# A change to a kernel

A Trainium2 kernel in Tile. Each change is traced through the code before it is run; then its result is given, and at the end why.

## The inputs

From the reference program:

~~~python
D_MODEL = 1024
BATCH = 1
SEQ = 1024
DEPTH = 2
N_META = 16
HEAD_DIM = 64
A_Q_HEADS = D_MODEL // HEAD_DIM
A_KV_HEADS = A_Q_HEADS // 4
IDX_HEADS = 8
IDX_DIM = 64
B_HEADS = D_MODEL // HEAD_DIM
D_FF = 4 * D_MODEL
BLOCK = 128
TOPK_MAX = 256
ROPE_THETA = 10000.0
EPS = 1e-6
N_A = DEPTH // 2
N_B = DEPTH - N_A
A_Q_W = A_Q_HEADS * HEAD_DIM
A_KV_W = A_KV_HEADS * HEAD_DIM
IDX_Q_W = IDX_HEADS * IDX_DIM
A_SPLITS = (A_Q_W, A_Q_W + A_KV_W, A_Q_W + 2 * A_KV_W,
            A_Q_W + 2 * A_KV_W + IDX_Q_W, A_Q_W + 2 * A_KV_W + IDX_Q_W + IDX_DIM)
A_IN_W = A_SPLITS[-1] + IDX_HEADS
B_W = B_HEADS * HEAD_DIM
KV_IN_W = 2 * B_W + B_HEADS
kernel_name = "yoco_dsa_fox_hybrid"
_drawn_inputs = setup_inputs
def setup_inputs(seed: int = 0) -> dict:
    key = jax.random.key(seed)
    ks = jax.random.split(key, 18)
    def dense(k, shape, fan_in, scale=1.0):
        return jax.random.normal(k, shape, jnp.float32) * (scale * fan_in ** -0.5)
    def gain(k, shape):
        return 1.0 + 0.02 * jax.random.normal(k, shape, jnp.float32)
    kv_kv = dense(ks[11], (D_MODEL, 2 * B_W), D_MODEL)
    kv_f = dense(ks[17], (D_MODEL, B_HEADS), D_MODEL, 0.25)
    return {
        "x": jax.random.normal(ks[0], (BATCH, SEQ, D_MODEL), jnp.float32),
        "meta_tokens": jax.random.normal(ks[1], (N_META, D_MODEL), jnp.float32),
        "attn_norm": gain(ks[2], (DEPTH, D_MODEL)),
        "mlp_norm": gain(ks[3], (DEPTH, D_MODEL)),
        "mlp_w1": dense(ks[4], (DEPTH, D_MODEL, D_FF), D_MODEL),
        "mlp_w2": dense(ks[5], (DEPTH, D_FF, D_MODEL), D_FF),
        "a_w_in": dense(ks[6], (N_A, D_MODEL, A_IN_W), D_MODEL),
        "a_q_gain": gain(ks[7], (N_A, HEAD_DIM)),
        "a_k_gain": gain(ks[8], (N_A, HEAD_DIM)),
        "a_w_out": dense(ks[9], (N_A, A_Q_W, D_MODEL), A_Q_W),
        "kv_norm": gain(ks[10], (D_MODEL,)),
        "kv_w": jnp.concatenate([kv_kv, kv_f], axis=1),
        "kv_f_bias": jax.random.uniform(ks[12], (B_HEADS,), jnp.float32, 1.0, 4.0),
        "kv_k_gain": gain(ks[13], (HEAD_DIM,)),
        "b_w_q": dense(ks[14], (N_B, D_MODEL, B_W), D_MODEL),
        "b_q_gain": gain(ks[15], (N_B, HEAD_DIM)),
        "b_w_out": dense(ks[16], (N_B, B_W, D_MODEL), B_W),
    }
def setup_inputs(seed=0):
    import zlib
    import numpy as np
    out = dict(_drawn_inputs(seed))
    spreads = {}
    factors = {'attn_norm': 3.578,
     'a_q_gain': 8.0,
     'a_k_gain': 8.0,
     'kv_norm': 8.0,
     'kv_k_gain': 8.0,
     'b_q_gain': 8.0}
    for name, (base, spread) in spreads.items():
        noise = np.random.default_rng([zlib.crc32(name.encode()), seed]).standard_normal(out[name].shape)
        drawn = base * np.exp(spread * noise) if base else spread * noise
        out[name] = __import__('jax').numpy.asarray(drawn.astype(out[name].dtype))
    for name, factor in factors.items():
        out[name] = (out[name] * factor).astype(out[name].dtype)
    return out
~~~

## The kernel

This version passes the check below. Parts that the changes do not touch are left out, as marked.

~~~python
import math
from contextlib import ExitStack
from itertools import islice
import concourse.bass as bass
import concourse.tile as tile
from concourse import mybir
from concourse.masks import make_identity
from concourse._compat import with_exitstack
F32 = mybir.dt.float32
F32R = mybir.dt.float32r
I32 = mybir.dt.int32
AF = mybir.ActivationFunctionType
OP = mybir.AluOpType
PSUM = bass.MemoryType.PSUM
P = 128
D = 1024
NK = D // P
SEQ = 1024
NMETA = 16
T = SEQ + NMETA
NB = SEQ // P
NW = NB + 1
HD = 64
AH = 16
AG = 4
IH = 8
FF = 4096
TOPK = 256
EPS = 1e-6
NEG = -1.0e30
FAR = -3.0e38
BIG = 2.0 ** 100
QW, KW = 1024, 256
CH_A = ((0, 348), (348, 346), (694, 346))
CH_Q = ((NMETA, 342), (NMETA + 342, 342), (NMETA + 684, 340))
CH_B = ((NMETA, 512), (NMETA + 512, 512))
CH_V = ((0, NMETA + 256), (NMETA + 256, 256), (NMETA + 512, 256), (NMETA + 768, 256))
SQW = 348
LOOKB = 2
PACE = 1.0
LAGB = (6, 3)
FILLS = (5, 10, 7, 8)
BPB = (2, 2, 1, 1, 2, 2, 1, 1)
L = [NMETA + P * (b + 1) for b in range(NB)]
SC_OFF = {}
_o = 0
for _b in range(1, NB):
    SC_OFF[_b] = _o
    _o += L[_b]
SC_W = _o
WIN = [(0, NMETA)] + [(NMETA + P * b, P) for b in range(NB)]
ACT_SET = (2, 3, 5, 6)
LAG = 2
def chunks_of(n):
    parts = -(-n // 512)
    size = -(-n // parts)
    size += size % 2
    out, s = [], 0
    while s < n:
        out.append((s, min(size, n - s)))
        s += size
    return out
@with_exitstack
def trunk(ctx: ExitStack, tc: tile.TileContext, x, meta_tokens, attn_norm, mlp_norm, mlp_w1, mlp_w2,
# ... lines 65 to 70 left out
    cst = ctx.enter_context(tc.tile_pool(name="cst", bufs=1))
    ps = ctx.enter_context(tc.tile_pool(name="ps", bufs=1, space=PSUM))
    wp = ctx.enter_context(tc.tile_pool(name="wp", bufs=2))
    big = ctx.enter_context(tc.tile_pool(name="big", bufs=1))
    n_ps = [0]
    def bank(tag="ps"):
        n_ps[0] += 1
        return ps.tile([P, 512], F32, tag=tag, name=f"ps{n_ps[0]}", bufs={"ps": 4, "pt": 3, "po": 1}[tag])
    nc.scalar.preload_act_table_set("natural_log_exp_and_others")
    ident = cst.tile([P, P], F32, name="ident")
    make_identity(nc, ident)
    sel = cst.tile([P, P], F32, name="sel")
# ... lines 83 to 85 left out
    sel2 = cst.tile([P, 2], F32, name="sel2")
# ... lines 87 to 89 left out
    ones = cst.tile([P, P], F32, name="ones")
    nc.vector.memset(ones, 1.0 / D)
    eps = cst.tile([P, 1], F32, name="eps")
    nc.vector.memset(eps, EPS)
    gains = cst.tile([P, 6], F32, name="gains")
    for i, g in enumerate((a_q_gain[0], a_k_gain[0], kv_k_gain, b_q_gain[0])):
        for half in range(2):
            nc.sync.dma_start(gains[HD * half:HD * half + HD, i:i + 1], g.rearrange("(p o) -> p o", o=1))
    G_AQ, G_AK, G_BK, G_BQ = (gains[:, i:i + 1] for i in range(4))
    ng = cst.tile([P, 4, NK], F32, name="ng")
    for i, g in enumerate((mlp_norm[0], mlp_norm[1], kv_norm, attn_norm[1])):
        nc.sync.dma_start(ng[:, i, :], g.rearrange("(k p) -> p k", p=P), allow_slow_non_contiguous=True)
    def copy(dst, src, scale=1.0):
        nc.scalar.activation(dst, src, AF.Copy, scale=scale)
    def f32(ap):
        return ap.bitcast(F32)
    def split(hi, lo, src, pool=False):
        copy(hi, src)
        (nc.gpsimd if pool else nc.vector).tensor_tensor(lo, src, f32(hi), OP.subtract)
    n_w = [0]
    def w_tiles():
        n_w[0] += 1
        i = n_w[0]
        return (wp.tile([P, NK, P], F32, tag="wr", name=f"wr{i}"), wp.tile([P, NK, P], F32R, tag="wh", name=f"wh{i}"),
                wp.tile([P, NK, P], F32R, tag="wl", name=f"wl{i}"))
    def weights(w, c0, n, r0=0, gain=None, pool=False):
        raw, wh, wl = w_tiles()
        nc.sync.dma_start(raw[:, :, 0:n], w[r0:r0 + D, c0:c0 + n].rearrange("(k p) m -> p k m", p=P))
        if gain is not None:
            nc.gpsimd.tensor_tensor(raw[:, :, 0:n], raw[:, :, 0:n],
                                    gain.rearrange("p (k o) -> p k o", o=1).to_broadcast([P, NK, n]), OP.mult)
        split(wh[:, :, 0:n], wl[:, :, 0:n], raw[:, :, 0:n], pool)
        return wh, wl
    def wide_weights(w, c0, gain=None):
        out_ = []
        for half in range(2):
            raw, wh, wl = (t.rearrange("p k m -> p (k m)").rearrange("p (k m) -> p k m", k=NK // 2) for t in w_tiles())
            nc.sync.dma_start(raw, w[half * 512:half * 512 + 512, c0:c0 + 256].rearrange("(k p) m -> p k m", p=P))
            if gain is not None:
                g = gain[:, 4 * half:4 * half + 4]
                nc.gpsimd.tensor_tensor(raw, raw, g.rearrange("p (k o) -> p k o", o=1).to_broadcast([P, NK // 2, 256]),
                                        OP.mult)
            split(wh, wl, raw)
            out_.append((wh, wl))
        return out_
    def gemm(w, c0, n, xh, xl, chunks, evac, r0=0, gain=None, pool=False):
        wh, wl = weights(w, c0, n, r0, gain, pool)
        outs = [bank("pt" if n_w[0] % 2 else "ps") for _ in chunks]
        for k in range(NK):
            for j, (a, b) in enumerate(((wh, xh), (wh, xl), (wl, xh))):
                for o, (s, m) in zip(outs, chunks):
                    nc.tensor.matmul(o[0:n, 0:m], a[:, k, 0:n], b[:, k, s:s + m],
                                     start=(k == 0 and j == 0), stop=(k == NK - 1 and j == 2))
            if k == NK - 1:
                evac([(o, s, m) for o, (s, m) in zip(outs, chunks)])
            yield
    def gemm_c(w, c0, n, xh, xl, chunks, evac, gain=None, pool=False, fine=False):
        wh, wl = weights(w, c0, n, 0, gain, pool)
        post = None
        for s, m in chunks:
            o = bank()
            for k in range(NK):
                for j, (a, b) in enumerate(((wh, xh), (wh, xl), (wl, xh))):
                    nc.tensor.matmul(o[0:n, 0:m], a[:, k, 0:n], b[:, k, s:s + m],
                                     start=(k == 0 and j == 0), stop=(k == NK - 1 and j == 2))
                if fine and k in (2, 5):
                    if post is not None:
                        post()
                        post = None
                    yield
            if post is not None:
                post()
            post = evac(o, s, m)
            yield
        if post is not None:
            post()
    def gemm_v(w, c0, xh, xl, evac, gain=None):
        ws = wide_weights(w, c0, gain)
        for t, (t0, n) in enumerate(WIN):
            o = bank()
            for half, (wh, wl) in enumerate(ws):
                for k in range(NK // 2):
                    for j, (a, b) in enumerate(((xh, wh), (xl, wh), (xh, wl))):
                        nc.tensor.matmul(o[:, 0:256], a[:, 4 * half + k, t0:t0 + P], b[:, k, :],
                                         start=(half == 0 and k == 0 and j == 0),
                                         stop=(half == 1 and k == NK // 2 - 1 and j == 2))
            evac(t, n, o)
            yield
    def weave(*gs):
        live = [[g[0], g[1], 0, g[2] if len(g) > 2 else 1.0] for g in gs]
        while live:
            x = min(live, key=lambda q: (q[2] + 0.5) / q[1] * q[3])
            if next(x[0], "end") == "end":
                live.remove(x)
            x[2] += 1
    def run(g):
        for _ in g:
            pass
    def pump(g, n):
        for _ in range(n):
            if next(g, "end") == "end":
                return False
        return True
    def chain(*gs):
        for g in gs:
            yield from g
    def alternate(a, b):
        live = True
        while live:
            live = False
            for g in (a, b):
                if next(g, "end") != "end":
                    live = True
                    yield
    def merge(a, na, b, nb):
        live = True
        while live:
            live = pump(a, na) | pump(b, nb)
    def newton(y, v, y2):
        nc.vector.scalar_tensor_tensor(y2, v, -0.5 * EPS, y2, OP.add, OP.mult)
        nc.vector.scalar_tensor_tensor(y, y2, 1.5, y, OP.add, OP.mult)
    def rsqrt_small(v, y, y2):
        nc.scalar.activation(y2, v, AF.Ln)
        nc.scalar.activation(y, y2, AF.Exp, scale=-0.5)
        nc.vector.tensor_tensor(y2, y, y, OP.mult)
        nc.vector.tensor_tensor(y2, y2, v, OP.mult)
        nc.vector.tensor_scalar(y2, y2, -0.5, 1.5, OP.mult, OP.add)
        nc.vector.tensor_tensor(y, y, y2, OP.mult)
    n_hn = [0]
    HW_ = 348
    def head_norm(hp, o, s, m, gain, dst, sqt, nb, ee=None):
        n_hn[0] += 1
        i = n_hn[0]
        src = o[:, 0:m]
        sq = sqt[:, 0:m]
        nc.scalar.activation(sq, src, AF.Square)
        return lambda: head_norm_rest(hp, i, src, sq, s, m, gain, dst, nb, ee)
    def head_norm_rest(hp, i, src, sq, s, m, gain, dst, nb, ee):
# ... lines 228 to 230 left out
        ln = hp.tile([P, HW_], F32, tag="ln", name=f"ln{i}", bufs=1)[:, 0:m]
        y = hp.tile([P, HW_], F32, tag="y", name=f"y{i}", bufs=1)[:, 0:m]
# ... lines 233 to 247 left out
    FULL = [P, NK, T]
    s3 = big.tile([P, IH, T], F32R, tag="A", name="qis")
    scb = big.tile(FULL, F32, tag="B", name="sc")
    sc = scb.rearrange("p k t -> p (k t)")
    spare = sc[:, SC_W:]
    eqb, rank = spare[:, 0:T], spare[:, T:2 * T]
# ... lines 254 to 257 left out
    def scs(b):
        return sc[:, SC_OFF[b]:SC_OFF[b] + L[b]]
    att_in = tc.alloc_tile_pool(name="att_in", bufs=1, reuse_waits="tile")
    tri = att_in.tile([P, P], F32, name="tri")
# ... lines 262 to 264 left out
    va = att_in.tile([P, NW, AG, P], F32R, name="va")
    ka = att_in.tile([P, AG // 2, T], F32, name="ka")
    s8 = att_in.tile([P, 3, NW * AH], F32, name="s8")
    xp = tc.alloc_tile_pool(name="xp", bufs=1)
    xh = xp.tile(FULL, F32R, name="xh")
    xl = xp.tile(FULL, F32R, name="xl")
    def x_rows(t):
        return meta_tokens if t == 0 else x[P * (t - 1):P * t, :]
    with tc.tile_pool(name="p0", bufs=6) as p0:
        gB = p0.tile([P, D], F32, name="gB", bufs=1)
        for t, (t0, n) in enumerate(WIN):
            xt = p0.tile([P, D], F32, tag="xt", name=f"xt{t}")
# ... lines 277 to 279 left out
            sq = p0.tile([P, D], F32, tag="xsq", name=f"xsq{t}", bufs=1)
            st = p0.tile([P, 4], F32, tag="st", name=f"st{t}")
# ... lines 282 to 289 left out
            for c in range(2):
                pt = bank().rearrange("p (j q) -> p j q", j=4)
                for j in range(4):
                    k = 4 * c + j
                    nc.tensor.transpose(pt[:, j, 0:n], xt[0:n, k * P:(k + 1) * P], ident[0:n, 0:n])
                split(xh[:, 4 * c:4 * c + 4, t0:t0 + n], xl[:, 4 * c:4 * c + 4, t0:t0 + n], pt[:, :, 0:n])
    w_in = a_w_in[0]
    with tc.tile_pool(name="inw", bufs=2, reuse_waits="tile") as iw:
        rc = iw.tile([P, T], F32, name="rc", bufs=1)
        rs = iw.tile([P, T], F32, name="rs", bufs=1)
        nc.sync.dma_start(rc, rope_cos)
        nc.sync.dma_start(rs, rope_sin)
        def rope(src, dst, rows, name):
            rot = iw.tile([P, T], F32, tag="rot", name=f"rot{name}", bufs=1)
            for q in range(0, rows, 32):
                o = q ^ 32
                nc.sync.dma_start(rot[q:q + 32], src[o:o + 32])
            nc.gpsimd.tensor_tensor(rot[0:rows], rot[0:rows], rs[0:rows], OP.mult)
            nc.gpsimd.tensor_tensor(src[0:rows], src[0:rows], rc[0:rows], OP.mult)
            nc.vector.tensor_tensor(dst, src[0:rows], rot[0:rows], OP.add)
        trifar = iw.tile([P, P], F32, name="trifar", bufs=1)
# ... lines 311 to 313 left out
        kih = iw.tile([P, T], F32R, name="kih", bufs=1)
        kil = iw.tile([P, T], F32R, name="kil", bufs=1)
        wsg = iw.tile([P, NB, IH], F32, name="wsg", bufs=1)
        wab = iw.tile([P, NB, IH], F32, name="wab", bufs=1)
        raws = {}
        def raw_tile(name, s):
            if s == 0:
                raws[name] = iw.tile([P, T], F32, tag="raw", name=f"raw_{name}")
            return raws[name]
        def ends(s):
            return s == CH_A[-1][0]
        def ki_evac(o, s, m):
# ... lines 326 to 330 left out
            rope(raw, raw[0:HD], HD, "ki")
            split(kih[0:HD], kil[0:HD], raw[0:HD])
            nc.sync.dma_start(f32(kih[HD:P]), f32(kih[0:HD]))
            nc.sync.dma_start(f32(kil[HD:P]), f32(kil[0:HD]))
            wt = bank()
            for b in range(1, NB):
                t0 = NMETA + P * b
                nc.tensor.transpose(wt[:, b * IH:b * IH + IH], wi[:, t0:t0 + P], ident[0:IH, 0:IH])
            wv = wt[:, IH:NB * IH].rearrange("p (b h) -> p b h", h=IH)
            nc.vector.tensor_scalar(wsg[:, 1:], wv, 0.0, 2.0, OP.is_ge, OP.mult)
            nc.vector.tensor_scalar(wsg[:, 1:], wsg[:, 1:], -1.0, None, OP.add)
            nc.vector.scalar_tensor_tensor(wab[:, 1:], wv, IH ** -0.5 * HD ** -0.5, wsg[:, 1:], OP.mult, OP.mult)
        def qi_evac(mi):
            def evac(o, s, m):
                raw = raw_tile(f"qi{mi}", s)
                copy(raw[:, s:s + m], o[:, 0:m])
                if not ends(s):
                    return
                rope(raw, raw, P, f"qi{mi}")
                e, o = 2 * mi, 2 * mi + 1
                copy(s3[0:HD, e], raw[0:HD])
                copy(s3[HD:P, o], raw[HD:P])
                nc.vector.tensor_tensor(s3[HD:P, e], raw[0:HD], f32(s3[0:HD, e]), OP.subtract)
                nc.vector.tensor_tensor(s3[0:HD, o], raw[HD:P], f32(s3[HD:P, o]), OP.subtract)
            return evac
        def k_evac(mi):
            def evac(o, s, m):
                raw = raw_tile(f"k{mi}", s)
                rest = head_norm(iw, o, s, m, G_AK, raw, sqa[:, s:], 1)
                def post():
                    rest()
                    if ends(s):
                        rope(raw, ka[:, mi], P, f"k{mi}")
                return post
            return evac
        def v_evac(t, n, o):
            split(va[0:n, t, :, 0:HD], va[0:n, t, :, HD:P], o[0:n, 0:KW].rearrange("p (g d) -> p g d", d=HD))
        rqb, qas = [], []
        def q_evac(mi):
            def evac(o, s, m):
                raw = raw_tile(f"q{mi}", s)
                nc.scalar.activation(sqa[:, s:s + m], o[:, 0:m], AF.Square)
                copy(raw[:, s:s + m], o[:, 0:m], G_AQ)
                if not ends(s):
                    return
                for t, (t0, n) in enumerate(WIN):
                    nc.tensor.matmul(rqb[0][:, t * AH + 2 * mi:t * AH + 2 * mi + 2], sqa[:, t0:t0 + P], sel2,
                                     start=True, stop=True)
                if mi == 0:
                    qas.append(big.tile(FULL, F32, tag="A", name="qa"))
                rope(raw, qas[0][:, mi], P, f"q{mi}")
            return evac
        def scores(b):
            sb = scs(b)
            t0 = NMETA + P * b
            for h in range(IH):
                for s, m in chunks_of(L[b]):
                    o = bank()
                    nc.tensor.matmul(o[:, 0:m], s3[:, h, t0:t0 + P], kih[:, s:s + m], start=True, stop=False)
                    nc.tensor.matmul(o[:, 0:m], s3[:, h, t0:t0 + P], kil[:, s:s + m], start=False, stop=True)
                    tm = iw.tile([P, 456], F32, tag="tm", name=f"tm{b}_{h}_{s}", bufs=2)
                    nc.scalar.activation(tm[:, 0:m], o[:, 0:m], AF.Relu, scale=wab[:, b, h:h + 1])
                    if h == 0:
                        nc.vector.tensor_scalar(sb[:, s:s + m], tm[:, 0:m], wsg[:, b, h:h + 1], None, OP.mult)
                    else:
                        nc.vector.scalar_tensor_tensor(sb[:, s:s + m], tm[:, 0:m], wsg[:, b, h:h + 1],
                                                       sb[:, s:s + m], OP.mult, OP.add)
                if h % 2:
                    yield
            nc.vector.tensor_tensor(sb[:, L[b] - P:], sb[:, L[b] - P:], trifar, OP.add)
        cand = iw.tile([P, 2, NB], I32, name="cand", bufs=1)
        flip = iw.tile([P, NB], I32, name="flip", bufs=1)
        cnt = iw.tile([P, 2, NB], F32, name="cnt", bufs=1)
        dlt = iw.tile([P, NB], I32, name="dlt", bufs=1)
        one = iw.tile([P, NB], I32, name="one", bufs=1)
        lim = iw.tile([P, NB], F32, name="lim", bufs=1)
        for b in range(1, NB):
            nc.vector.memset(lim[:, b:b + 1], float(L[b] - 2 * TOPK + 1 if b in ACT_SET else L[b] - TOPK))
        def count(b, dst, th, op):
            nc.vector.tensor_scalar(eqb[:, 0:L[b]], scs(b), th, None, op, OP.add, accum_out=dst[:, b:b + 1])
        def threshold(b0, b1):
            bs = slice(b0, b1)
            on_act = [b for b in range(b0, b1) if b in ACT_SET]
            on_dve = [b for b in range(b0, b1) if b not in ACT_SET]
            for b in range(b0, b1):
                count(b, cnt[:, 0], 0.0, OP.is_ge)
            nc.vector.tensor_scalar(dlt[:, bs], cnt[:, 0, bs], float(TOPK), -1.0, OP.is_lt, OP.mult)
            nc.vector.tensor_scalar(cand[:, 0, bs], dlt[:, bs], 1 << 30, None, OP.bitwise_xor)
            nc.vector.tensor_scalar(one[:, bs], dlt[:, bs], 2.0, 1.0, OP.mult, OP.add)
            yield
            cur = 0
            for bit in range(30, -1, -1):
                nxt = (1 << (bit - 1)) if bit else 0
                cf = cand[:, cur].bitcast(F32)
                for b in on_act:
                    nc.scalar.activation(ajunk[:, 0:L[b]], scs(b), AF.Sign, bias=cf[:, b:b + 1], scale=-1.0,
                                         accum_out=cnt[:, cur, b:b + 1])
                nc.vector.tensor_scalar(flip[:, bs], cand[:, cur, bs], nxt, None, OP.bitwise_xor)
                for b in on_dve:
                    count(b, cnt[:, cur], cf[:, b:b + 1], OP.is_lt)
                nc.vector.tensor_tensor(dlt[:, bs], cnt[:, cur, bs], lim[:, bs], OP.is_gt)
                nc.vector.scalar_tensor_tensor(cand[:, 1 - cur, bs], dlt[:, bs], bit, flip[:, bs],
                                               OP.logical_shift_left, OP.bitwise_xor)
                cur = 1 - cur
                yield
            up = cand[:, 1 - cur]
            nc.vector.tensor_tensor(up[:, bs], cand[:, cur, bs], one[:, bs], OP.add)
            for b in range(b0, b1):
                count(b, cnt[:, 0], up.bitcast(F32)[:, b:b + 1], OP.is_ge)
            nc.vector.tensor_scalar(dlt[:, bs], cnt[:, 0, bs], float(TOPK), None, OP.is_ge)
            nc.vector.tensor_tensor(one[:, bs], one[:, bs], dlt[:, bs], OP.mult)
            nc.vector.tensor_tensor(cand[:, cur, bs], cand[:, cur, bs], one[:, bs], OP.add)
            th = cand[:, cur].bitcast(F32)
            yield
            for b in range(b0, b1):
                mask(b, th)
                yield
        def mask(b, th):
            sb = scs(b)
            n = L[b]
            t = th[:, b:b + 1]
            count(b, cnt[:, 0], t, OP.is_gt)
            nc.vector.tensor_scalar(eqb[:, 0:n], sb, t, None, OP.is_equal)
            nc.vector.tensor_tensor_scan(rank[:, 0:n], eqb[:, 0:n], eqb[:, 0:n], 0.0, OP.add, OP.max)
            nc.vector.tensor_scalar(cnt[:, 1, b:b + 1], cnt[:, 0, b:b + 1], -1.0, float(TOPK), OP.mult, OP.add)
            nc.vector.scalar_tensor_tensor(eqb[:, 0:n], rank[:, 0:n], cnt[:, 1, b:b + 1], eqb[:, 0:n],
                                           OP.is_le, OP.mult)
            nc.vector.scalar_tensor_tensor(rank[:, 0:n], sb, t, eqb[:, 0:n], OP.is_gt, OP.add)
            nc.gpsimd.tensor_scalar(sb, rank[:, 0:n], -NEG, NEG, OP.mult, OP.add)
            nc.gpsimd.tensor_tensor(sb[:, n - P:], sb[:, n - P:], tri, OP.add)
        def a_gemm(c0, n, evac):
            return gemm_c(w_in, c0, n, xh, xl, CH_A, evac, pool=True)
        run(a_gemm(QW + 2 * KW + 512, HD + IH, ki_evac))
        for mi in range(IH // 2):
            run(a_gemm(QW + 2 * KW + mi * P, P, qi_evac(mi)))
        run(chain(*[a_gemm(QW + mi * P, P, k_evac(mi)) for mi in range(2)]))
        weave((chain(*[scores(b) for b in range(1, 5)]), 16), (gemm_v(w_in, QW + KW, xh, xl, v_evac), 9))
        rqb.append(bank())
        thr = threshold(1, 5)
        weave((chain(*[scores(b) for b in range(5, NB)]), 12),
              (chain(*[a_gemm(mi * P, P, q_evac(mi)) for mi in range(2)]), 6), (thr, 37))
        if "sc" in dbg:
            nc.sync.dma_start(dbg["sc"], sc[:, 0:SC_W])
        weave((threshold(5, NB), 36), (chain(*[a_gemm(mi * P, P, q_evac(mi)) for mi in range(2, QW // P)]), 18))
        qa = qas[0]
        rv, ry, ry2 = (s8[:, i] for i in range(3))
        nc.vector.tensor_scalar(rv, rqb[0][:, 0:NW * AH], EPS, None, OP.add)
        rsqrt_small(rv, ry, ry2)
        nc.vector.tensor_scalar(rv, ry, HD ** -0.5, None, OP.mult)
        nc.vector.tensor_scalar(ry2, ry, -(HD ** -0.5), None, OP.mult)
        sp8, sn8 = rv, ry2
        nc.vector.memset(bias0[:, 0:NMETA], 0.0)
        nc.vector.tensor_copy(bias0[:, NMETA:L[0]], tri)
    xp.release()
    if "qa" in dbg:
        nc.sync.dma_start(dbg["qa"], qa)
        nc.sync.dma_start(dbg["ka"], ka)
        nc.sync.dma_start(dbg["bias"], sc[:, 0:SC_W])
    with tc.tile_pool(name="atw", bufs=2, reuse_waits="tile") as aw:
        ks = aw.tile([P, AG, 2, T], F32R, name="ks", bufs=1)
        for g in range(AG):
            p0_, p1_ = HD * (g % 2), HD * (g % 2) + HD
            o0, o1 = HD - p0_, P - p0_
            split(ks[p0_:p1_, g, 0], ks[p0_:p1_, g, 1], ka[p0_:p1_, g // 2])
            nc.sync.dma_start(f32(ks[o0:o1, g]), f32(ks[p0_:p1_, g]))
        def q_stack(t0, name):
            qs = aw.tile([P, AH, P], F32R, tag="qs", name=f"qs{name}")
            qb = qa[:, :, t0:t0 + P]
            copy(qs[0:HD, 0::2], qb[0:HD])
            copy(qs[HD:P, 1::2], qb[HD:P])
            nc.gpsimd.tensor_tensor(qs[HD:P, 0::2], qb[0:HD], f32(qs[0:HD, 0::2]), OP.subtract)
            nc.gpsimd.tensor_tensor(qs[0:HD, 1::2], qb[HD:P], f32(qs[HD:P, 1::2]), OP.subtract)
            return qs
        def pv_out(po, g, t0, n, name):
            pov = po[:, 0:4 * n].rearrange("p (i e q) -> p i e q", i=2, e=2)
            for c0, e in ((0, 0), (HD, 1)):
                dst = qa[c0:c0 + HD, 2 * g:2 * g + 2, t0:t0 + n]
                copy(dst, pov[HD - c0:P - c0, :, e])
                nc.vector.tensor_tensor(dst, dst, pov[c0:c0 + HD, :, e], OP.add)
        def meta_block():
            qs = q_stack(0, "m")
            o = bank()
            M = NMETA
            for h in range(AH):
                for v in range(2):
                    nc.tensor.matmul(o[:, h * M:h * M + M], qs[:, h, :], ks[:, h // 4, v, 0:M],
                                     start=(v == 0), stop=(v == 1))
            pm = aw.tile([M, AH * M + P], F32, name="pm", bufs=1)
            nc.vector.memset(pm, 0.0)
            p3 = pm[:, 0:AH * M].rearrange("p (h s) -> p h s", s=M)
            o3 = o[0:M, 0:AH * M].rearrange("p (h s) -> p h s", s=M)
            st = aw.tile([M, 2, AH], F32, name="stm", bufs=1)
            tb = tri[0:M, 0:M].rearrange("p (o s) -> p o s", o=1).to_broadcast([M, AH, M])
            def bc(a):
                return a.rearrange("p (h o) -> p h o", o=1).to_broadcast([M, AH, M])
            nc.vector.tensor_tensor(p3, o3, bc(sp8[0:M, 0:AH]), OP.mult)
            nc.vector.tensor_tensor(p3, p3, tb, OP.add)
            nc.vector.reduce_max(st[:, 0], p3, axis=mybir.AxisListType.X)
            nc.vector.tensor_tensor(p3, p3, bc(st[:, 0]), OP.subtract)
            nc.scalar.activation(p3, p3, AF.Exp)
            nc.vector.reduce_sum(st[:, 1], p3, axis=mybir.AxisListType.X)
            nc.vector.reciprocal(st[:, 1], st[:, 1])
            nc.vector.tensor_tensor(p3, p3, bc(st[:, 1]), OP.mult)
            pt = bank()
            for h in range(AH):
                nc.tensor.transpose(pt[:, h * M:h * M + M], pm[:, h * M:h * M + P], ident[0:M, 0:M])
            th = aw.tile([M, 2, AH * M], F32R, name="thm", bufs=1)
            split(th[:, 0], th[:, 1], pt[0:M, 0:AH * M])
            for g in range(AG):
                po = bank()
                for v in range(2):
                    nc.tensor.matmul(po[:, 0:4 * M], va[0:M, 0, g, :], th[:, v, 4 * g * M:4 * g * M + 4 * M],
                                     start=(v == 0), stop=(v == 1))
                pv_out(po, g, 0, M, f"m{g}")
        pbuf = [aw.tile([P, T], F32, name=f"pb{i}", bufs=1) for i in range(8)]
        pbuf += [spare[:, i * T:i * T + T] for i in range(2)] + [ka[:, i] for i in range(2)]
        n_p = [0]
        def unit(b, g, qs, pr):
            n = L[b]
            bias = bias0 if b == 0 else scs(b)
            cs = chunks_of(n)
            mx = aw.tile([P, 4, 4], F32, tag="mx", name=f"mx{b}_{g}")
            nm = aw.tile([P, 4, 4], F32, tag="nm", name=f"nm{b}_{g}", bufs=3)
            w = (b + 1) * AH + 4 * g
            for j in range(4):
                h = 4 * g + j
                pj = pbuf[n_p[0] % len(pbuf)]
                n_p[0] += 1
                pr.append(pj)
                for ci, (s, m) in enumerate(cs):
                    o = bank()
                    for v in range(2):
                        nc.tensor.matmul(o[:, 0:m], qs[:, h, :], ks[:, g, v, s:s + m], start=(v == 0), stop=(v == 1))
                    dst = nm[:, 0, j:j + 1] if ci == len(cs) - 1 else mx[:, j, ci:ci + 1]
                    nc.vector.tensor_tensor_reduce(pj[:, s:s + m], o[:, 0:m], bias[:, s:s + m], 1.0,
                                                   2.0 * NEG if ci == 0 else mx[:, j, ci - 1:ci], OP.add, OP.max, dst)
                    yield
                if j % 2:
                    pair = slice(j - 1, j + 1)
                    nc.vector.tensor_tensor(nm[:, 1, pair], nm[:, 0, pair], sn8[:, w + j - 1:w + j + 1], OP.mult)
                    for i in (j - 1, j):
                        nc.scalar.activation(pr[i][:, 0:n], pr[i][:, 0:n], AF.Exp, bias=nm[:, 1, i:i + 1],
                                             scale=sp8[:, w + i:w + i + 1], accum_out=nm[:, 2, i:i + 1])
                    nc.vector.reciprocal(nm[:, 3, pair], nm[:, 2, pair])
                    for i in (j - 1, j):
                        nc.gpsimd.tensor_scalar(pr[i][:, 0:n], pr[i][:, 0:n], nm[:, 3, i:i + 1], 0.0, OP.mult, OP.add)
                    yield
        LOOK = 2
        def pv_stream(units):
            steps = [(b, g, pr, kb) for b, g, pr in units for kb in range(b + 2)]
            ths = {}
            def front(i):
                b, g, pr, kb = steps[i]
                rows = NMETA if kb == 0 else P
                c0 = 0 if kb == 0 else NMETA + P * (kb - 1)
                pt = bank("pt")
                for j in range(4):
                    nc.tensor.transpose(pt[:, j * P:j * P + P], pr[j][:, c0:c0 + P], ident)
                th = aw.tile([P, 2, 512], F32R, tag="th", name=f"th{b}_{g}_{kb}", bufs=3)
                split(th[0:rows, 0], th[0:rows, 1], pt[0:rows])
                ths[i] = th
            for i in range(LOOK):
                front(i)
            for i, (b, g, pr, kb) in enumerate(steps):
                if i + LOOK < len(steps):
                    front(i + LOOK)
                if kb == 0:
                    po = bank("po")
                rows = NMETA if kb == 0 else P
                th = ths.pop(i)
                for v in range(2):
                    nc.tensor.matmul(po, va[0:rows, kb, g, :], th[0:rows, v], start=(kb == 0 and v == 0),
                                     stop=(kb == b + 1 and v == 1))
                if kb == b + 1:
                    pv_out(po, g, NMETA + P * b, P, f"{b}_{g}")
                yield
        meta_block()
        units = [(b, g, []) for b in range(NB) for g in range(AG)]
        pvs = pv_stream(units)
        n_s = {}
        for u, (b, g, pr) in enumerate(units):
            if g == 0:
                qs = q_stack(NMETA + P * b, str(b))
            if u < LAG:
                run(unit(b, g, qs, pr))
            else:
                bp = units[u - LAG][0]
                weave((unit(b, g, qs, pr), 4 * len(chunks_of(L[b])) + 2), (islice(pvs, bp + 2), bp + 2))
        run(pvs)
    att_in.release()
    if "att" in dbg:
        nc.sync.dma_start(dbg["att"], qa)
    ep = tc.alloc_tile_pool(name="ep", bufs=1, reuse_waits="tile")
    def feed(h, mi, gain, s0, xh, xl, acc, name):
        sl = h[:, mi, s0:]
        if gain is None:
            split(xh[:, mi, s0:], xl[:, mi, s0:], sl)
        else:
            g = gain[:, mi:mi + 1]
            copy(xh[:, mi, s0:], sl, g)
# ... lines 631 to 633 left out
        else:
            sq = ep.tile([P, T], F32, tag="sq", name=f"fsq{name}{mi}")
            nc.scalar.activation(sq[:, s0:], sl, AF.Square)
            nc.gpsimd.tensor_tensor(acc[:, s0:], acc[:, s0:], sq[:, s0:], OP.add)
    def mean_square(acc, chunks):
        for s, m in chunks:
            ss = bank()
            nc.tensor.matmul(ss[:, 0:m], ones, acc[:, s:s + m], start=True, stop=True)
            nc.vector.tensor_scalar(acc[:, s:s + m], ss[:, 0:m], EPS, None, OP.add)
    def project_out(att, w, h, chunks, s0, xh, xl, acc, gain, resid, name):
        with tc.tile_pool(name=f"op{name}", bufs=1, reuse_waits="tile") as op:
            ah = op.tile(FULL, F32R, name=f"ah{name}")
            al = op.tile(FULL, F32R, name=f"al{name}")
            for k in range(NK):
                split(ah[:, k, s0:], al[:, k, s0:], att[:, k, s0:])
            if resid is not None:
                resid(op)
            def out_evac(mi):
                def evac(outs):
                    for o, s, m in outs:
                        nc.vector.tensor_tensor(h[:, mi, s:s + m], h[:, mi, s:s + m], o[:, 0:m], OP.add)
                    feed(h, mi, gain, s0, xh, xl, acc, name)
                return evac
            run(chain(*[gemm(w, mi * P, P, ah, al, chunks, out_evac(mi)) for mi in range(NK)]))
    def x_transposed(op):
        for t, (t0, n) in enumerate(WIN):
            xt = op.tile([P, D], F32, tag="xt2", name=f"xt2{t}", bufs=3)
            nc.sync.dma_start(xt[0:n], x_rows(t))
            for c in range(2):
                pt = bank().rearrange("p (j q) -> p j q", j=4)
                for j in range(4):
                    k = 4 * c + j
                    nc.tensor.transpose(pt[:, j, 0:n], xt[0:n, k * P:(k + 1) * P], ident[0:n, 0:n])
                copy(ht[:, 4 * c:4 * c + 4, t0:t0 + n], pt[:, :, 0:n])
    ht = big.tile(FULL, F32, tag="B", name="ht")
    xh = big.tile(FULL, F32R, tag="A", name="xh0")
    xl = ep.tile(FULL, F32R, tag="xl", name="xl0")
    acc = ep.tile([P, T], F32, tag="acc", name="acc0")
    project_out(qa, a_w_out[0], ht, CH_A, 0, xh, xl, acc, ng[:, 0], x_transposed, "a")
    if "h1" in dbg:
        nc.sync.dma_start(dbg["h1"], ht)
    def mlp(h, layer, chunks, s0, xh, xl, acc, after):
        w1, w2 = mlp_w1[layer], mlp_w2[layer]
        with tc.tile_pool(name=f"mlp{layer}", bufs=2, reuse_waits="tile") as mp:
            rh = mp.tile(FULL, F32R, name=f"rh{layer}", bufs=1)
            rl = mp.tile(FULL, F32R, name=f"rl{layer}", bufs=1)
            mean_square(acc, chunks)
            r2 = mp.tile([P, T], F32, name=f"r2{layer}", bufs=1)
            for s, m in chunks:
                nc.vector.reciprocal(r2[:, s:s + m], acc[:, s:s + m])
            acc2 = ep.tile([P, T], F32, tag="acc", name=f"acc{layer + 1}") if layer == 0 else None
            def up_evac(c, mi):
                def evac(outs):
                    for o, s, m in outs:
                        r = mp.tile([P, 512], F32, tag="r", name=f"r{layer}{c}{mi}_{s}")
                        nc.scalar.activation(r[:, 0:m], o[:, 0:m], AF.Relu)
                        nc.gpsimd.tensor_tensor(r[:, 0:m], r[:, 0:m], r[:, 0:m], OP.mult)
                        split(rh[:, mi, s:s + m], rl[:, mi, s:s + m], r[:, 0:m])
                return evac
            def down_evac(c, mi):
                last = c == FF // D - 1
                def evac(outs):
                    for o, s, m in outs:
                        u = mp.tile([P, 512], F32, tag="u", name=f"u{layer}{c}{mi}_{s}")
                        nc.vector.tensor_tensor(u[:, 0:m], o[:, 0:m], r2[:, s:s + m], OP.mult)
                        (nc.vector if last else nc.gpsimd).tensor_tensor(h[:, mi, s:s + m], h[:, mi, s:s + m],
                                                                         u[:, 0:m], OP.add)
                    if last and layer == 0:
                        after(mp, mi, acc2)
                return evac
            for c in range(FF // D):
                run(chain(*[gemm(w1, c * D + mi * P, P, xh, xl, chunks, up_evac(c, mi)) for mi in range(NK)]))
                for mi in range(NK):
                    g = gemm(w2, mi * P, P, rh, rl, chunks, down_evac(c, mi), r0=c * D)
                    if layer and c == FF // D - 1 and mi:
                        pump(g, 5)
                        after(mp, mi - 1, None)
                    run(g)
            if layer:
                after(mp, NK - 1, None)
        return acc2
    xb = {}
    def to_b(mp, mi, acc2):
        if mi == 0:
            xb["h"] = big.tile(FULL, F32R, tag="A", name="xhb")
            xb["l"] = ep.tile(FULL, F32R, tag="xl", name="xlb")
        feed(ht, mi, None, 0, xb["h"], xb["l"], acc2, "b")
# ... lines 721 to 723 left out
    xh, xl = xb["h"], xb["l"]
    hsp = tc.dram_tile([P, NK, T], F32, name="hsp")
    nc.sync.dma_start(hsp, ht)
    cdr = tc.dram_tile([AH, T], F32, name="cdr")
    G_KV, G_ATT = ng[:, 2], ng[:, 3]
    with tc.tile_pool(name="bw", bufs=2, reuse_waits="tile") as bw:
        mean_square(vb_, CH_A)
        rt = bw.tile([P, 3, NW], F32, name="rt", bufs=1)
# ... lines 732 to 740 left out
        cq = bw.tile([P, NB, AH], F32, name="cq", bufs=1)
        sqb = ep.tile([P, T], F32, tag="sq", name="sqb")
        def f_evac(outs):
            z = bw.tile([P, T], F32, tag="kr", name="z")
            c8 = bw.tile([P, T], F32, tag="kr", name="c8")
            fb = bw.tile([P, 1], F32, name="fb", bufs=1)
# ... lines 747 to 766 left out
        def sq_tile():
            i = n_hn[0] % 2
            return sqb[:, i * SQW:i * SQW + SQW]
        def bk_evac(mi):
            def evac(o, s, m):
                if s == 0:
                    kr[mi] = bw.tile([P, T], F32, tag="kr", name=f"kr{mi}")
                return head_norm(bw, o, s, m, G_BK, kr[mi], sq_tile(), 2, vb_)
            return evac
        vst = {}
        def bv_evac(t):
            def evac(o, s, m):
                if s == 0:
                    vst[t] = bw.tile([P, NW, 2, P], F32R, tag="bvs", name=f"bvs{t}")
                raw = sqb[:, 2 * SQW:2 * SQW + m]
                copy(raw, o[:, 0:m])
                return lambda: v_rest(t, raw, s, m)
            return evac
        def v_rest(t, raw, s, m):
                pt = bank().rearrange("p (j q) -> p j q", j=4)
                ws = [(w, t0, n) for w, (t0, n) in enumerate(WIN) if s <= t0 < s + m]
                for j, (w, t0, n) in enumerate(ws):
                    nc.tensor.transpose(pt[0:n, j, :], raw[:, t0 - s:t0 - s + n], ident)
                for j, (w, t0, n) in enumerate(ws):
                    src = pt[0:n, j].rearrange("p (i d) -> p i d", i=2)
                    hi, lo = vst[t][0:n, w, :, 0:HD], vst[t][0:n, w, :, HD:P]
                    copy(hi, src, rtok[0:n, w:w + 1])
                    nc.vector.scalar_tensor_tensor(lo, src, rtok[0:n, w:w + 1], f32(hi), OP.mult, OP.subtract)
        qb_ = big.tile(FULL, F32, tag="B", name="qb")
        def bq_evac(mi):
            def evac(o, s, m):
                return head_norm(bw, o, s, m, G_BQ, qb_[:, mi], sq_tile(), 2, vb_)
            return evac
        def q_gemm(t):
            return gemm_c(b_w_q[0], t * P, P, xh, xl, CH_Q, bq_evac(t), gain=G_ATT, fine=True)
        def k_gemm(t):
            return gemm_c(kv_w, t * P, P, xh, xl, CH_A, bk_evac(t), gain=G_KV, fine=True)
        def v_gemm(t):
            return gemm_c(kv_w, D + t * P, P, xh, xl, CH_V, bv_evac(t), gain=G_KV, fine=True)
        def qkv(t):
            return chain(q_gemm(t), k_gemm(t), v_gemm(t))
# ... lines 808 to 813 left out
        def stage_0(h):
            t = h // 2
            a0, a1 = HD * (h % 2), HD * (h % 2) + HD
            o0, o1 = HD - a0, P - a0
            ks = bw.tile([P, 2, K0], F32R, tag="bk0", name=f"bk0{h}")
            split(ks[a0:a1, 0], ks[a0:a1, 1], kr[t][a0:a1, 0:K0])
            nc.sync.dma_start(f32(ks[o0:o1]), f32(ks[a0:a1]))
            cb = bw.tile([P, T], F32, tag="bcb", name=f"bcb{h}", bufs=1)
            nc.sync.dma_start(cb, cdr[h:h + 1, :].to_broadcast([P, T]))
            return ks, cb, stage_q(h, 0)
        def stage_1(h):
            t = h // 2
            a0, a1 = HD * (h % 2), HD * (h % 2) + HD
            o0, o1 = HD - a0, P - a0
            ks = bw.tile([P, 2, 512], F32R, tag="bk1", name=f"bk1{h}", bufs=1)
            split(ks[a0:a1, 0], ks[a0:a1, 1], kr[t][a0:a1, K0:])
            nc.sync.dma_start(f32(ks[o0:o1]), f32(ks[a0:a1]))
            return ks, stage_q(h, 1)
        def stage_q(h, half):
            a0, a1 = HD * (h % 2), HD * (h % 2) + HD
            o0, o1 = HD - a0, P - a0
            qs = bw.tile([P, 512], F32R, tag=f"bq{half}", name=f"bq{h}_{half}", bufs=1)
            q = qb_[a0:a1, h // 2, NMETA + 512 * half:NMETA + 512 * half + 512]
            copy(qs[a0:a1], q)
            nc.vector.tensor_tensor(qs[o0:o1], q, f32(qs[a0:a1]), OP.subtract)
            return qs
        def fox_unit(h, half, st, pr):
            mx = bw.tile([P, 4, 4], F32, tag="bmx", name=f"bmx{h}_{half}")
            nm = bw.tile([P, 4, 4], F32, tag="bnm", name=f"bnm{h}_{half}", bufs=3)
            cb = st[0][1]
            qs = st[half][-1]
            for j in range(4):
                b = 4 * half + j
                n = L[b]
                pj = bw.tile([P, n], F32, tag=f"bp{b}", name=f"bp{b}_{h}", bufs=BPB[b])
# ... lines 849 to 876 left out
        def fox_stream(units):
            steps = [(h, half, pr, kb) for h, half, pr in units for kb in range(4 * half + 5)]
            ths = {}
            def front(i):
                h, half, pr, kb = steps[i]
                rows = NMETA if kb == 0 else P
                c0 = 0 if kb == 0 else NMETA + P * (kb - 1)
                j0 = max(0, kb - 1 - 4 * half)
                pt = bank("pt")
                for j in range(j0, 4):
                    nc.tensor.transpose(pt[:, j * P:j * P + P], pr[j][:, c0:c0 + P], ident)
                th = bw.tile([P, 2, 512], F32R, tag="bth", name=f"bth{h}_{half}_{kb}", bufs=LOOKB + 1)
                split(th[0:rows, 0, j0 * P:], th[0:rows, 1, j0 * P:], pt[0:rows, j0 * P:])
                ths[i] = th, rows, j0
# ... lines 891 to 909 left out
        units = [(h, half, []) for h in range(AH) for half in range(2)]
        pvs = fox_stream(units)
# ... lines 912 to 914 left out
        for u, (h, half, pr) in enumerate(units):
# ... lines 916 to 936 left out
    h2 = big.tile(FULL, F32, tag="A", name="h2")
    nc.sync.dma_start(h2[:, :, NMETA:], hsp[:, :, NMETA:])
    xl = ep.tile(FULL, F32R, tag="xl", name="xl1")
    acc = ep.tile([P, T], F32, tag="acc", name="acc9")
    xh = big.tile(FULL, F32R, tag="B", name="xh1")
    project_out(qb_, b_w_out[0], h2, CH_B, NMETA, xh, xl, acc, ng[:, 1], None, "o")
    def to_out(mp, mi, _):
        ot = mp.tile([P, NB, P], F32, tag="ot", name=f"ot{mi}")
        for half in range(2):
            pt = bank()
            for j in range(4):
                t0 = NMETA + P * (4 * half + j)
                nc.tensor.transpose(pt[:, j * P:j * P + P], h2[:, mi, t0:t0 + P], ident)
            copy(ot[:, 4 * half:4 * half + 4], pt.rearrange("p (j q) -> p j q", j=4))
        nc.sync.dma_start(out[:, mi * P:mi * P + P].rearrange("(b p) d -> p b d", p=P), ot)
    mlp(h2, 1, CH_B, NMETA, xh, xl, acc, to_out)
    ep.release()
_INS = ["x", "meta_tokens", "attn_norm", "mlp_norm", "mlp_w1", "mlp_w2", "a_w_in", "a_q_gain", "a_k_gain",
        "a_w_out", "kv_norm", "kv_w", "kv_f_bias", "kv_k_gain", "b_w_q", "b_q_gain", "b_w_out"]
_OUT = (1, 1024, 1024)
def rope_tables():
    import numpy as np
    half = HD // 2
    inv = np.float32(1.0) / np.power(10000.0, np.arange(0, HD, 2) / HD).astype(np.float32)
    ang = (np.arange(T, dtype=np.float32)[None, :] * inv[:, None]).astype(np.float64)
    cos, sin = np.cos(ang).astype(np.float32), np.sin(ang).astype(np.float32)
    c = np.concatenate([cos] * 4, axis=0)
    s = np.concatenate([-sin, sin] * 2, axis=0)
    assert c.shape == (4 * half, T)
    return np.ascontiguousarray(c), np.ascontiguousarray(s)
def kernel(**inputs):
# ... lines 968 to 976 left out
    for name, a in named:
        arrays[f"in_{name}_dram"] = a
        args.append(nc.dram_tensor(f"in_{name}_dram", a.shape, _mybir.dt.from_np(a.dtype), kind="ExternalInput").ap())
    args.append(nc.dram_tensor("out_0_dram", _OUT, _mybir.dt.float32, kind="ExternalOutput").ap())
# ... lines 981 to 985 left out
~~~

## The check

Each version is built for the chip and then run in the instruction-level simulator with its race detector on. The run must end, and the outputs must be finite and agree with the reference within bounds. A version can fail by a data race, a semaphore race, a deadlock, NaN or inf, wrong values, a read of memory that it has not written, or a refusal by the build. The simulator fills memory that was never written with NaN and refuses most reads of bytes that still belong to an earlier tile. Tile gives a tile its slot at its first write; tiles of one tag take their slots in the order in which the code first writes them, while other ready work may be reordered; a deadlock over slots is found when the kernel is built.

## Change 1, to the kernel above

~~~diff
--- before.py
+++ after.py
@@ -48,9 +48,12 @@
     SC_OFF[_b] = _o
     _o += L[_b]
 SC_W = _o
+SPARE = NK * T - SC_W
 WIN = [(0, NMETA)] + [(NMETA + P * b, P) for b in range(NB)]
 ACT_SET = (2, 3, 5, 6)
 LAG = 2
+THR_Q = 16
+THR_A = (1, 1, 1, 1, 1)
 def chunks_of(n):
     parts = -(-n // 512)
     size = -(-n // parts)
@@ -398,12 +401,12 @@
                 if h % 2:
                     yield
             nc.vector.tensor_tensor(sb[:, L[b] - P:], sb[:, L[b] - P:], trifar, OP.add)
-        cand = iw.tile([P, 2, NB], I32, name="cand", bufs=1)
-        flip = iw.tile([P, NB], I32, name="flip", bufs=1)
-        cnt = iw.tile([P, 2, NB], F32, name="cnt", bufs=1)
-        dlt = iw.tile([P, NB], I32, name="dlt", bufs=1)
-        one = iw.tile([P, NB], I32, name="one", bufs=1)
-        lim = iw.tile([P, NB], F32, name="lim", bufs=1)
+        cand = att_in.tile([P, 2, NB], I32, name="cand")
+        flip = att_in.tile([P, NB], I32, name="flip", bufs=1)
+        cnt = att_in.tile([P, 2, NB], F32, name="cnt", bufs=1)
+        dlt = att_in.tile([P, NB], I32, name="dlt", bufs=1)
+        one = att_in.tile([P, NB], I32, name="one", bufs=1)
+        lim = att_in.tile([P, NB], F32, name="lim", bufs=1)
         for b in range(1, NB):
             nc.vector.memset(lim[:, b:b + 1], float(L[b] - 2 * TOPK + 1 if b in ACT_SET else L[b] - TOPK))
         def count(b, dst, th, op):
@@ -471,7 +474,8 @@
               (chain(*[a_gemm(mi * P, P, q_evac(mi)) for mi in range(2)]), 6), (thr, 37))
         if "sc" in dbg:
             nc.sync.dma_start(dbg["sc"], sc[:, 0:SC_W])
-        weave((threshold(5, NB), 36), (chain(*[a_gemm(mi * P, P, q_evac(mi)) for mi in range(2, QW // P)]), 18))
+        thr = threshold(5, NB)
+        weave((islice(thr, THR_Q), THR_Q), (chain(*[a_gemm(mi * P, P, q_evac(mi)) for mi in range(2, QW // P)]), 18))
         qa = qas[0]
         rv, ry, ry2 = (s8[:, i] for i in range(3))
         nc.vector.tensor_scalar(rv, rqb[0][:, 0:NW * AH], EPS, None, OP.add)
@@ -488,14 +492,15 @@
         nc.sync.dma_start(dbg["bias"], sc[:, 0:SC_W])
     with tc.tile_pool(name="atw", bufs=2, reuse_waits="tile") as aw:
         ks = aw.tile([P, AG, 2, T], F32R, name="ks", bufs=1)
-        for g in range(AG):
-            p0_, p1_ = HD * (g % 2), HD * (g % 2) + HD
-            o0, o1 = HD - p0_, P - p0_
-            split(ks[p0_:p1_, g, 0], ks[p0_:p1_, g, 1], ka[p0_:p1_, g // 2])
-            nc.sync.dma_start(f32(ks[o0:o1, g]), f32(ks[p0_:p1_, g]))
-        def q_stack(t0, name):
-            qs = aw.tile([P, AH, P], F32R, tag="qs", name=f"qs{name}")
-            qb = qa[:, :, t0:t0 + P]
+        for i, (s, e) in enumerate(((0, L[1]), (L[1], L[4]), (L[4], T))):
+            for g in range(AG):
+                p0_, p1_ = HD * (g % 2), HD * (g % 2) + HD
+                o0, o1 = HD - p0_, P - p0_
+                split(ks[p0_:p1_, g, 0, s:e], ks[p0_:p1_, g, 1, s:e], ka[p0_:p1_, g // 2, s:e], pool=i > 0)
+                nc.sync.dma_start(f32(ks[o0:o1, g, :, s:e]), f32(ks[p0_:p1_, g, :, s:e]))
+        def q_stack(t0, n, name):
+            qs = aw.tile([P, AH, n], F32R, tag=f"qs{n}", name=f"qs{name}", bufs=2 if n == P else 1)
+            qb = qa[:, :, t0:t0 + n]
             copy(qs[0:HD, 0::2], qb[0:HD])
             copy(qs[HD:P, 1::2], qb[HD:P])
             nc.gpsimd.tensor_tensor(qs[HD:P, 0::2], qb[0:HD], f32(qs[0:HD, 0::2]), OP.subtract)
@@ -508,12 +513,12 @@
                 copy(dst, pov[HD - c0:P - c0, :, e])
                 nc.vector.tensor_tensor(dst, dst, pov[c0:c0 + HD, :, e], OP.add)
         def meta_block():
-            qs = q_stack(0, "m")
+            qs = q_stack(0, NMETA, "m")
             o = bank()
             M = NMETA
             for h in range(AH):
                 for v in range(2):
-                    nc.tensor.matmul(o[:, h * M:h * M + M], qs[:, h, :], ks[:, h // 4, v, 0:M],
+                    nc.tensor.matmul(o[0:M, h * M:h * M + M], qs[:, h, :], ks[:, h // 4, v, 0:M],
                                      start=(v == 0), stop=(v == 1))
             pm = aw.tile([M, AH * M + P], F32, name="pm", bufs=1)
             nc.vector.memset(pm, 0.0)
@@ -531,11 +536,13 @@
             nc.vector.reduce_sum(st[:, 1], p3, axis=mybir.AxisListType.X)
             nc.vector.reciprocal(st[:, 1], st[:, 1])
             nc.vector.tensor_tensor(p3, p3, bc(st[:, 1]), OP.mult)
+            yield
             pt = bank()
             for h in range(AH):
                 nc.tensor.transpose(pt[:, h * M:h * M + M], pm[:, h * M:h * M + P], ident[0:M, 0:M])
             th = aw.tile([M, 2, AH * M], F32R, name="thm", bufs=1)
             split(th[:, 0], th[:, 1], pt[0:M, 0:AH * M])
+            yield
             for g in range(AG):
                 po = bank()
                 for v in range(2):
@@ -543,8 +550,12 @@
                                      start=(v == 0), stop=(v == 1))
                 pv_out(po, g, 0, M, f"m{g}")
         pbuf = [aw.tile([P, T], F32, name=f"pb{i}", bufs=1) for i in range(8)]
-        pbuf += [spare[:, i * T:i * T + T] for i in range(2)] + [ka[:, i] for i in range(2)]
-        n_p = [0]
+        kaf = ka.rearrange("p c t -> p (c t)")
+        free = SPARE - T
+        pa = [spare[:, free:free + T]] + [kaf[:, i * L[4]:i * L[4] + L[4]] for i in range(3)]
+        pb = [spare[:, free:free + T], ka[:, 0], ka[:, 1], rank]
+        def p_tiles(u, b):
+            return (pbuf[0:4], pbuf[4:8], pa if b <= 4 else pb)[u % 3]
         def unit(b, g, qs, pr):
             n = L[b]
             bias = bias0 if b == 0 else scs(b)
@@ -554,8 +565,7 @@
             w = (b + 1) * AH + 4 * g
             for j in range(4):
                 h = 4 * g + j
-                pj = pbuf[n_p[0] % len(pbuf)]
-                n_p[0] += 1
+                pj = p_tiles(AG * b + g, b)[j]
                 pr.append(pj)
                 for ci, (s, m) in enumerate(cs):
                     o = bank()
@@ -604,18 +614,25 @@
                 if kb == b + 1:
                     pv_out(po, g, NMETA + P * b, P, f"{b}_{g}")
                 yield
-        meta_block()
+        meta = meta_block()
         units = [(b, g, []) for b in range(NB) for g in range(AG)]
         pvs = pv_stream(units)
-        n_s = {}
+        qs = {0: q_stack(NMETA, P, "0")}
         for u, (b, g, pr) in enumerate(units):
-            if g == 0:
-                qs = q_stack(NMETA + P * b, str(b))
-            if u < LAG:
-                run(unit(b, g, qs, pr))
-            else:
-                bp = units[u - LAG][0]
-                weave((unit(b, g, qs, pr), 4 * len(chunks_of(L[b])) + 2), (islice(pvs, bp + 2), bp + 2))
+            if g == 1 and b + 1 < NB:
+                qs[b + 1] = q_stack(NMETA + P * (b + 1), P, str(b + 1))
+            todo = [(unit(b, g, qs[b], pr), 4 * len(chunks_of(L[b])) + 2)]
+            if u >= LAG:
+                n = units[u - LAG][0] + 2
+                todo.append((islice(pvs, n), n))
+            if b < 5:
+                n = min(THR_A[b], 36)
+                todo.append((islice(thr, n), n))
+            weave(*todo)
+            if u == 20 - 1:
+                run(thr)
+            if u in (5, 6, 7):
+                next(meta, None)
         run(pvs)
     att_in.release()
     if "att" in dbg:
~~~

### Trace

1. Hunks in order.
 - New constants: `SPARE = NK * T - SC_W`, `THR_Q = 16`, `THR_A` of five ones.
 - `cand`, `flip`, `cnt`, `dlt`, `one`, `lim` move from pool `iw` to `att_in`.
 - `threshold(5, NB)` becomes `thr`; 16 steps run beside the q GEMMs, the rest later.
 - `ks` is built in three column ranges, the later two with the subtract on GpSimd.
 - `q_stack` takes a width, giving tags `qs128` and `qs16`.
 - `meta_block` uses 16 query columns, writes `o[0:M, ...]` and becomes a generator with two yields.
 - The P buffers become three sets of four, with `pa` for b up to 4 and `pb` after.
 - The main loop builds `qs[b + 1]` at g == 1, weaves `thr`, and advances `meta` after u = 5, 6, 7.

2. Constants. L is 144, 272, 400, 528, 656, 784, 912, 1040. `SC_W` sums entries 1 to 7, which is 4592. `SPARE` is 8320 - 4592 = 3728. `free` is 3728 - 1040 = 2688. So `eqb` is spare 0:1040, `rank` is 1040:2080, and the new buffer is 2688:3728.

3. Does the split generator get all its steps before `scs(5)` is read? `threshold(5, NB)` yields once after the first counts, 31 times for bits 30 to 0, once after the final count and three times for masks: 36. The first weave takes 16. `islice` stops at its limit without pulling an extra item. Units u = 0 to 19 (b = 0 to 4) take one each: 20. The total is 36, and `run(thr)` at u = 19 finishes the body. The bit loop ends with yield 32, taken at u = 15. The masks of blocks 5, 6 and 7 are taken at u = 17, 18 and 19. The first read of `scs(5)` as `bias` is at u = 20. Closed by `if u == 20 - 1: run(thr)`.

4. Does the remaining part touch a tile of the closed `iw`? It uses `cand`, `flip`, `cnt`, `dlt`, `one` and `lim`, all now in `att_in`. It also uses `eqb`, `rank` and `scs(b)` in `scb`, `tri` in `att_in`, and `ajunk`. `trifar`, `wsg` and `wab` belong to `scores`, which has ended. The definition of `ajunk`, with `sqa` and `bias0`, is in left-out lines. None of the printed `iw` lines makes it.

5. Does `thr` overwrite live P values, or the reverse? Counts write `eqb[:, 0:L[b]]`, and masks write `rank`. For b up to 4 the sets are `pbuf[0:4]`, `pbuf[4:8]` and `pa`, which holds spare 2688: and three slices of `ka`. None touches 0:2080. `rank` enters only through `pb`, first at u = 20 since 20 % 3 = 2. By then all masks are issued, and the GpSimd read of `rank` in the mask of block 7 precedes the unit's write in program order. Both are views of `scb`, so the write waits for the read. Closed by `pa if b <= 4 else pb`.

6. What of the hidden occupants of spare 2080:3728? The old P buffers took 0:2080, so `bias0`, which is read beside them, likely lies above. `bias0` is read for u = 0 to 3, and only u = 2 writes `pa[0]` then, at 2688:2832. `sqa` is dead once the q GEMMs end. `ajunk` is written through u = 15. By then `pa[0]` has been written at u = 2, 5, 8, 11, 14 with ends 2832, 2960, 3088, 3088 and 3216. A clash needs `ajunk` or `bias0` inside those ranges. The left-out lines decide it. This stays as a residual risk, not a finding.

7. Step 6 lists lengths by unit; checked: u = 5 is b = 1 (272), u = 8 is b = 2 (400), u = 11 is b = 2 (400), u = 14 is b = 3 (528), u = 17 is b = 4 (656, end 3344). Those ends stand.

8. Is a P set reused before its PV is issued? Unit u fills set u % 3. The `pvs` steps of unit u run in the weave at u + 2, and set reuse is at u + 3. The look-ahead `front(i + LOOK)` reads at most two steps on, into unit u - 1, whose four buffers are complete. At the change of set, unit 17 is consumed at u = 19 and unit 20 writes `pb`. Slices of `kaf` end at 3 * 656 = 1968, within 2080. The last transpose column for block b is 16 + 128b + 128 = L[b], so only written columns are read.

9. `ka` is overwritten first at u = 2. Its readers are the `ks` splits, all issued before. The ranges 0:272, 272:656 and 656:1040 cover every column, and each DMA copies to the other 64 partitions what the split has just written. With `pool=True`, GpSimd reads `ka` and `ks`, both in SBUF, so the Trainium skill's PSUM ban does not apply.

10. `meta_block`. `lhsT` is [128, 16] and `rhs` is [128, 16], so the output is 16 partitions, matching `o[0:M, h * M:h * M + M]`. Each head's pair start/stop closes before the next start. The Trainium skill's PSUM page says a start clears the bank's bits but not its data, so finished columns survive. The reader `o3 = o[0:M, ...]` reads exactly the written rows. Three `next` calls at u = 5, 6, 7 cover softmax, transposes and PV. `qa[:, :, 0:16]` is read in the first and overwritten only in the third; other PV outputs start at column 16. The result is in `qa` before `att_in.release()`.

11. `q_stack` slots. `qs128` has 2: qs[0], then qs[1] at u = 1. qs[2] at u = 5 needs the slot of qs[0], whose last matmuls were issued at u = 3. The last, qs[7], is made at u = 25, after unit 23 ended qs[5]. Each reads `qa` of block b + 1 before that block's `pv_out` writes it. No slot cycle.

12. PSUM tags. No bank is held across a `meta` yield: `o` is read before the first and `pt` before the second. `thm` and `pm` are single tiles used once. `thr` uses no PSUM. No deadlock appears.

13. Space. The moved tiles are 64+32+64+32+32+32 = 256 bytes per partition, and both pools were live together before, so the `iw` phase is unchanged. There the printed tiles come to about: `big` 66560, `xp` 66560, `wp` 24576, constants 1700, `att_in` 29.2 K, `iw` 36.6 K, near 225.8 K bytes. The `atw` phase now has `ks` 33280, `qs` 16384 + 1024, `pbuf` 33280, `th` 12288 and 4 K of small tiles, about 100.3 K. With `big`, `wp`, `att_in` and constants it is near 222.9 K, below the phase that already fits.

14. Numeric state of `cnt`. `threshold(1, 5)` is exhausted by its weave before `threshold(5, NB)` starts, and the columns 5:8 are the second's own. The moved `lim` is memset before either. `sp8` and `sn8` live in `s8`, which `thr` does not touch.

15. Weighing. No printed line gives a fault. The riskiest new access is `spare[:, free:free + T]` beside the still running `thr`. On the printed side it is closed by `eqb` and `rank` ending at 2080, below 2688. The unseen place of `ajunk` and `bias0` is the remaining doubt, and it would show as wrong values. The forecast is that the version passes.

Verdict before the run: it passes the check (chance of passing: 77 in 100).

### Result

The version passed the check.

## Why change 1 passed

A near version deadlocked:

~~~text
DeadlockException: Deadlock detected!
Tile wh20_7139 (needed by I-7142, InstActivation from kernel.py::105) is waiting for a slot of tag 'wh' of pool 'wp' (bufs=2); all of that tag's slots are held by wh18_6963, wh19_7050.
Tile wr22_7316 (needed by I-7319, InstDMACopy from kernel.py::119) is waiting for a slot of tag 'wr' of pool 'wp' (bufs=2); all of that tag's slots are held by wr20_7138, wr21_7227.
Tile qsm_3625 (needed by I-3626, InstActivation from kernel.py::105) is waiting for a slot of tag 'qs' of pool 'atw' (bufs=2); all of that tag's slots are held by qs1_3319, qs2_3559.
[cut]
~~~

From that version to this one (the hunks that bear on the fault; 4 others are left out):

~~~diff
--- before.py
+++ after.py
@@ -498,7 +499,7 @@
                 split(ks[p0_:p1_, g, 0, s:e], ks[p0_:p1_, g, 1, s:e], ka[p0_:p1_, g // 2, s:e], pool=i > 0)
                 nc.sync.dma_start(f32(ks[o0:o1, g, :, s:e]), f32(ks[p0_:p1_, g, :, s:e]))
-        def q_stack(t0, name):
-            qs = aw.tile([P, AH, P], F32R, tag="qs", name=f"qs{name}")
-            qb = qa[:, :, t0:t0 + P]
+        def q_stack(t0, n, name):
+            qs = aw.tile([P, AH, n], F32R, tag=f"qs{n}", name=f"qs{name}", bufs=2 if n == P else 1)
+            qb = qa[:, :, t0:t0 + n]
             copy(qs[0:HD, 0::2], qb[0:HD])
             copy(qs[HD:P, 1::2], qb[HD:P])
@@ -513,10 +514,10 @@
                 nc.vector.tensor_tensor(dst, dst, pov[c0:c0 + HD, :, e], OP.add)
         def meta_block():
-            qs = q_stack(0, "m")
+            qs = q_stack(0, NMETA, "m")
             o = bank()
             M = NMETA
             for h in range(AH):
                 for v in range(2):
-                    nc.tensor.matmul(o[:, h * M:h * M + M], qs[:, h, :], ks[:, h // 4, v, 0:M],
+                    nc.tensor.matmul(o[0:M, h * M:h * M + M], qs[:, h, :], ks[:, h // 4, v, 0:M],
                                      start=(v == 0), stop=(v == 1))
             pm = aw.tile([M, AH * M + P], F32, name="pm", bufs=1)
~~~

The place most exposed is the meta block's query stack, now first written at `next(meta, None)` after u = 5. By then `qs1` and `qs2` are both live. `qs1` serves u = 4 to 7, and `qs2` is built at u = 5 under `if g == 1 and b + 1 < NB`.

In the near version all stacks shared `tag="qs"` with two slots. The message names `qsm` waiting on exactly `qs1` and `qs2`. A slot of `qs1` frees only after the matmuls of u = 6 and 7. Those matmuls write `ps` banks requested after the meta block's `o = bank()`. Banks of one tag are first written in code order, and `o` needs `qsm`, so the circle closes. The bank link is likely, since the printed message does not name it. The `wh` and `wr` waits belong to the later output projection and are likely knock-on.

Here `tag=f"qs{n}"` with `bufs=2 if n == P else 1` and `q_stack(0, NMETA, "m")` give `qsm` its own `qs16` slot, so it waits for no block stack. `qs128` alternates safely: `qs[2]` needs only `qs[0]`, last used at u = 3.

The deciding rule is the stated slot and first-write order, together with the code. The near version deadlocked in the build, so no program reached a chip.

The trace in hindsight. The forecast was right. Steps 11 and 12 decided it, though thinly: step 11 traced `qs128` but never said that `qsm` at u = 5 meets two live stacks, and neither step tested the order of `ps` banks behind `o`.

Step 13 is false in two sums. "near 225.8 K bytes": the printed tiles give 66560 + 66560 + 24576 + 1700 + 29248 + 36576 = 225220. "near 222.9 K": 66560 + 24576 + 29248 + 1700 + 100288 = 222372. The comparison of the phases stands.

Steps 4 and 6 rested on left-out lines for `ajunk`, `sqa` and `bias0`. The pass settles that their placement did no detected harm under the check. It settles nothing about the chip.

To carry over. When a block of work is delayed into a loop, list which tiles of its tag are live at its new place, and check whether their release depends on PSUM banks of one tag requested after the delayed block's own bank.
